# A change to a kernel

A Trainium2 kernel in Tile for eight cores. Each change is traced through the code before it is run; then its result is given, and at the end why.

## The inputs

From the reference program:

~~~python
D_MODEL = 2048
BATCH = 1
SEQ = 256
DEPTH = 1
FOX_HEADS = 8
FOX_HEAD_DIM = 128
FOX_BLOCK = 128
GDN_HEADS = 8
GDN_HEAD_DIM = 128
GDN_CONV = 4
GDN_CHUNK = 64
MLSTM_HEADS = 8
MLSTM_QK_DIM = 64
MLSTM_V_DIM = 128
MLSTM_CHUNK = 64
D_FF = 5632
FFN_CONV = 3
N_BRANCH = 3
EPS = 1e-6
FOX_W = FOX_HEADS * FOX_HEAD_DIM
GDN_W = GDN_HEADS * GDN_HEAD_DIM
MLSTM_QK_W = MLSTM_HEADS * MLSTM_QK_DIM
MLSTM_V_W = MLSTM_HEADS * MLSTM_V_DIM
IN_SPLITS = (
    ("fox_q", FOX_W), ("fox_k", FOX_W), ("fox_v", FOX_W), ("fox_f", FOX_HEADS),
    ("gdn_qkv", 3 * GDN_W), ("gdn_z", GDN_W), ("gdn_b", GDN_HEADS), ("gdn_a", GDN_HEADS),
    ("ml_q", MLSTM_QK_W), ("ml_k", MLSTM_QK_W), ("ml_v", MLSTM_V_W),
    ("ml_i", MLSTM_HEADS), ("ml_f", MLSTM_HEADS), ("ml_o", MLSTM_V_W),
    ("gate", N_BRANCH * D_MODEL),
)
D_IN = sum(w for _, w in IN_SPLITS)
kernel_name = "hybrid_fox_gdn_mlstm_convffn"
~~~

## The kernel

This version passes the check below. Parts that the changes do not touch are left out, as marked.

~~~python
from concourse import mybir
import concourse.bass as bass
from concourse.masks import make_identity
BF = mybir.dt.bfloat16
F32 = mybir.dt.float32
A = mybir.AluOpType
AF = mybir.ActivationFunctionType
X = mybir.AxisListType.X
EPS = 1e-6
GROUP = [list(range(8))]
AX = ("core_a", "core_b", "hbm")
NEG = -1e30
def input_shard_spec():
    return {
        "x": (None, None, AX),
        "norm_mix_g": (None, AX),
        "fox_f_bias": (None, AX),
        "gdn_a_log": (None, AX),
        "gdn_dt_bias": (None, AX),
        "ml_i_bias": (None, AX),
        "ml_f_bias": (None, AX),
        "w_fox_proj": (None, None, AX),
        "w_gdn_proj": (None, None, AX),
        "w_ml_proj": (None, None, AX),
        "w_out": (None, None, AX),
        "w_down": (None, None, AX),
        "norm_ffn_g": (None, AX),
        "norm_final_g": (AX,),
    }
def kernel(tc, ins, outs):
    nc = tc.nc
    with tc.sbuf_pool(name="wt", bufs=1) as wt, tc.sbuf_pool(name="sb", bufs=1) as sb, \
            tc.sbuf_pool(name="rot", bufs=2) as rot, \
            tc.psum_pool(name="mm", bufs=3) as pmm, tc.psum_pool(name="sm", bufs=5) as psm, \
            tc.manual_schedule(engines={mybir.EngineType.PE}):
        body(tc, nc, ins, outs, wt, sb, rot, pmm, psm)
def body(tc, nc, ins, outs, wt, sb, rot, pmm, psm):
    V, S, G, T = nc.vector, nc.scalar, nc.gpsimd, nc.tensor
    pid = nc.partition_id()
    x = ins["x"][0]
    w_in = ins["w_in"][0]
    w_up = ins["w_up"][0]
    def mmp(shape=(128, 256), dt=F32):
        return pmm.tile(list(shape), dt, name="mmt", tag="mm")
    def smp(shape, dt=F32):
        return psm.tile(list(shape), dt, name="smt", tag="sm")
    def ag(dst, src, stream):
        with tc.collective(replica_groups=GROUP, shared_outs=[dst], sems=1, stream=stream) as cc:
            (recv,) = cc.sems
            nd = len(src.shape)
            names = "abcd"[: nd - 1]
            pat = "R p " + " ".join(names) + " -> S p R " + " ".join(names)
            inc = cc.remote_dma_broadcast_einops(dst, src, remote_sem=recv, repeat=pat)
            cc.wait_inc(recv, 16, acquire=[dst])
    xsl = sb.tile([128, 2, 256], BF, name="xsl")
    nc.sync.dma_start(out=xsl[:], in_=x.rearrange("(t p) c -> p t c", p=128))
    sga = sb.tile([2, 128], BF, name="sga")
    nc.scalar.dma_start(out=sga[:], in_=ins["norm_mix_g"][0].rearrange("(k p) -> k p", p=128))
    wz = sb.tile([128, 256], BF, name="wz")
    V.memset(wz[:], 0.0)
    idf = sb.tile([128, 128], F32, name="idf")
    make_identity(nc, idf[:])
    idb = sb.tile([128, 128], BF, name="idb")
    V.tensor_copy(out=idb[:], in_=idf[:])
    stg = sb.tile([64, 128], BF, name="stg")
    V.memset(stg[:], 0.0)
    dum = sb.tile([1, 1], F32, name="dum")
    V.memset(dum[:], 0.0)
    S.activation(out=dum[:], in_=dum[:], func=AF.Tanh)
    cw = ins["gdn_conv_w"][0].rearrange("j (t c) -> j t c", t=3)
    for j in range(4):
        nc.scalar.dma_start(out=stg[16 + 3 * j:19 + 3 * j, :], in_=cw[j, :, bass.ds(pid * 128, 128)])
    prm = sb.tile([128, 6], BF, name="prm")
    V.memset(prm[:], 0.0)
    for i, n in ((4, "ml_f_bias"), (2, "gdn_dt_bias"), (5, "gdn_a_log"), (0, "fox_f_bias"), (3, "ml_i_bias")):
        nc.gpsimd.dma_start(out=prm[:, i:i + 1], in_=ins[n][0:1, 0:1].partition_broadcast(128).rearrange("a b c -> a (b c)"))
    sgb = sb.tile([6, 128], BF, name="sgb")
    wk = w_in.rearrange("(k p) c -> p k c", p=128)
    chain = []
    def bulk(out, in_, depth=2):
        i = nc.sync.dma_start(out=out, in_=in_)
        if len(chain) >= depth:
            tc.add_manual_dep(i.ins, chain[-depth].ins.name,
                              mybir.DependencyInfo(mybir.DependencyClass.Sync, mybir.DependencyReason.DATA),
                              reason="bound the loads in flight")
        chain.append(i)
    def wload(name, parts):
        n = sum(p[1] for p in parts)
        t = wt.tile([128, 16, n], BF, name=name, tag=name)
        o = 0
        for off, w in parts:
            bulk(t[:, :, o:o + w], wk[:, :, bass.ds(pid * w + off, w)])
            o += w
        return t
    w_gk = wload("w_gk", [(3080 + 1024, 128)])
    goff = pid * 1024 + (pid + 5) // 8 * 8 + (pid + 4) // 8 * 1024 + (pid + 2) // 8 * 1040 + (pid + 1) // 8 * 16
    w_grp = [wt.tile([128, 2, 16, 256], BF, name=f"w_grp{i}", tag=f"grp{i}") for i in range(2)]
    wsa = sb.tile([128, 16, 40], BF, name="wsa")
    for i in range(4):
        for hf in range(2):
            bulk(w_grp[i // 2][:, i % 2, hf * 8:hf * 8 + 8], wk[:, hf * 8:hf * 8 + 8, bass.ds(goff + 256 * i, 256)])
        if i == 0:
            nc.sync.dma_start(out=stg[28:29, :], in_=ins["gdn_norm_g"][0:1, :])
            nc.sync.dma_start(out=stg[29:30, :], in_=ins["ml_norm_g"][0:1, :])
            nc.sync.dma_start(out=stg[36:38, :], in_=ins["norm_ffn_g"][0].rearrange("(k p) -> k p", p=128))
            nc.sync.dma_start(out=wsa[:, :, 0:8], in_=wk[:, :, 3072:3080])
            nc.sync.dma_start(out=wsa[:, :, 8:24], in_=wk[:, :, 7176:7192])
            nc.sync.dma_start(out=wsa[:, :, 24:40], in_=wk[:, :, 9240:9256])
    w_qk = wload("w_qk", [(7192, 64), (7704, 64)])
    gb = ins["gate_bias"][0].rearrange("(b c) -> b c", b=3)
    for b in range(3):
        nc.sync.dma_start(out=sgb[2 * b:2 * b + 2, :],
                          in_=gb[b, bass.ds(pid * 256, 256)].rearrange("(j p) -> j p", p=128))
    BO = (2, 0, 1)
    w_gate = {b: wload(f"w_gate{b}", [(10280 + 2048 * b, 256)]) for b in BO}
    w_pr = {}
    for b in BO:
        n = ("w_fox_proj", "w_gdn_proj", "w_ml_proj")[b]
        t = wt.tile([128, 8, 256], BF, name=n + "_t", tag=f"prj{b}")
        bulk(t[:], ins[n][0].rearrange("(k p) c -> p k c", p=128))
        w_pr[b] = t
    w_o = wt.tile([128, 16, 256], BF, name="w_o", tag="xt")
    for h in range(2):
        bulk(w_o[:, h * 8:h * 8 + 8, :], ins["w_out"][0][h * 1024:(h + 1) * 1024, :].rearrange("(k p) c -> p k c", p=128))
    wuk = w_up.rearrange("(k p) c -> p k c", p=128)
    wua = wt.tile([128, 16, 2, 256], BF, name="wua", tag="grp0")
    for kk in range(2):
        for h in range(2):
            bulk(wua[:, kk * 8:(kk + 1) * 8, h, :], wuk[:, kk * 8:(kk + 1) * 8, bass.ds(pid * 704 + 5632 * h, 256)])
    wub = [wt.tile([128, 8, 2, 384], BF, name=f"wub{kk}", tag=("grp1", "wub1")[kk]) for kk in range(2)]
    wmx = wt.tile([128, 16, 128], BF, name="wmx", tag="w_qk")
    def load_wub(kk):
        for h in range(2):
            bulk(wub[kk // 2][:, kk % 2 * 4:kk % 2 * 4 + 4, h, :],
                 wuk[:, kk * 4:(kk + 1) * 4, bass.ds(pid * 704 + 5632 * h + 256, 384)])
    load_wub(0)
    load_wub(1)
    def wu(k, h, i):
        if i < 2:
            return wua[:, k, h, i * 128:(i + 1) * 128]
        return wub[k // 8][:, k % 8, h, (i - 2) * 128:(i - 1) * 128]
    fst = sb.tile([36, 128], BF, name="fst")
    V.memset(fst[:], 0.0)
    fcw = ins["ffn_conv_w"][0].rearrange("j (h c) -> j h c", h=2)
    for j in range(3):
        for h in range(2):
            r0 = (j * 2 + h) * 6
            nc.sync.dma_start(out=fst[r0:r0 + 5, :],
                                in_=fcw[j, h, bass.ds(pid * 704, 640)].rearrange("(a p) -> a p", p=128))
            nc.sync.dma_start(out=fst[r0 + 5:r0 + 6, h * 64:h * 64 + 64],
                                in_=fcw[j, h:h + 1, bass.ds(pid * 704 + 640, 64)])
    gfin = sb.tile([128, 256], BF, name="gfin")
    nc.sync.dma_start(out=gfin[:], in_=ins["norm_final_g"][:].partition_broadcast(128))
    wps = smp([128, 256])
    def warm(n):
        for _ in range(n):
            T.matmul(wps[:], lhsT=wz[:, 0:128], rhs=wz[:], start=True, stop=True)
    warm(9)
    gps0 = smp([128, 2], BF)
    T.transpose(gps0[:], sga[:], idb[0:2, 0:2])
    gmix = sb.tile([128, 2], F32, name="gmx")
    V.tensor_copy(out=gmix[:], in_=gps0[:])
    xm32 = sb.tile([128, 258], F32, name="xm")
    xm = xm32[:, 0:256].bitcast(BF)
    xa = wt.tile([128, 8, 258], F32, name="xa", tag="xT")
    xsp = pmm.tile([128, 2, 256], BF, name="xps", tag="mm")
    for j in range(2):
        for t in range(2):
            T.transpose(xsp[:, j, t * 128:(t + 1) * 128], xsl[:, t, j * 128:(j + 1) * 128], idb[:])
        V.tensor_scalar(out=xm[:, j * 256:(j + 1) * 256], in0=xsp[:, j, :], scalar1=gmix[:, j:j + 1], scalar2=None, op0=A.mult)
    junk = sb.tile([128, 256], BF, name="junk")
    for t in range(2):
        S.activation(out=junk[:], in_=xsl[:, t, :], func=AF.Square, accum_out=xm32[:, 256 + t:257 + t])
    xsT = sb.tile([128, 2, 256], F32, name="xsT")
    S.activation(out=xsT[:], in_=xsp[:], func=AF.Copy)
    ag(xa[:], xm32[:], "x")
    def xTk(k, lo=0, n=256):
        b = k % 2 * 128
        return xa[:, k // 2, b + lo // 2:b + (lo + n) // 2].bitcast(BF)
    warm(24)
    onesf = sb.tile([128, 128], F32, name="onesf")
    V.memset(onesf[:], 1.0)
    halfn = sb.tile([128, 8], F32, name="halfn")
    V.memset(halfn[:], -0.5)
    rstd = sb.tile([128, 2], F32, name="rstd")
    V.tensor_reduce(out=rstd[:], in_=xa[:, :, 256:258].rearrange("p r t -> p t r"), axis=X, op=A.add)
    V.tensor_scalar(out=rstd[:], in0=rstd[:], scalar1=1.0 / 2048, scalar2=EPS, op0=A.mult, op1=A.add)
    G.tensor_tensor(out=rstd[:], in0=rstd[:], in1=halfn[:, 0:2], op=A.pow)
    hrstd = sb.tile([128, 2], F32, name="hrstd")
    V.tensor_scalar(out=hrstd[:], in0=rstd[:], scalar1=0.5, scalar2=None, op0=A.mult)
    def bcast(dst, col2):
        ps = smp([128, 2, 128])
        for t in range(2):
            T.matmul(ps[:, t, :], lhsT=col2[:, t:t + 1].to_broadcast([128, 128]), rhs=idf[:], start=True, stop=True)
        V.tensor_copy(out=dst, in_=ps[:].rearrange("p a b -> p (a b)"))
    def proj_T(ps, w, c0, cn):
        for k in range(16):
            T.matmul(ps, lhsT=w[:, k, c0:c0 + cn], rhs=xTk(k), start=(k == 0), stop=(k == 15))
    def proj_tok(ps, w, t, n):
        for k in range(16):
            T.matmul(ps, lhsT=xTk(k, t * 128, 128), rhs=w(k), start=(k == 0), stop=(k == 15))
    def filler():
        for h in range(8):
            ps = mmp()
            for k in range(16):
                T.matmul(ps[:], lhsT=w_grp[h // 4][:, h // 2 % 2, k, h % 2 * 128:h % 2 * 128 + 128], rhs=xTk(k),
                         start=(k == 0), stop=(k == 15))
                if k == 15:
                    V.tensor_tensor(out=snd[:, h, :], in0=ps[:], in1=rb[:], op=A.mult)
                    if h == 7:
                        with tc.collective(replica_groups=GROUP, shared_outs=[rcv[:]], sems=1, stream="a2a") as cc:
                            (recv,) = cc.sems
                            cc.remote_dma_broadcast_einops(rcv[:], snd[:], remote_sem=recv, rearrange="R p S f -> S p R f")
                            cc.wait_inc(recv, 16, acquire=[rcv[:]])
                yield
        ps = mmp()
        for k in range(16):
            T.matmul(ps[:], lhsT=w_qk[:, k, :], rhs=xTk(k), start=(k == 0), stop=(k == 15))
            if k == 15:
                V.tensor_tensor(out=mq[:], in0=ps[0:64, :], in1=rb[0:64, :], op=A.mult)
                V.tensor_tensor(out=mk[:], in0=ps[64:128, :], in1=rb[64:128, :], op=A.mult)
            yield
        for b in BO:
            for j in range(2):
                ps = mmp()
                for k in range(16):
                    T.matmul(ps[:], lhsT=w_gate[b][:, k, j * 128:(j + 1) * 128], rhs=xTk(k), start=(k == 0), stop=(k == 15))
                    if k == 15:
                        gt = rot.tile([128, 256], F32, name="gt", tag="f256", bufs=5)
                        V.tensor_tensor(out=gt[:], in0=ps[:], in1=rb[:], op=A.mult)
                        i = b * 2 + j
                        S.activation(out=thg[:, i, :], in_=gt[:], func=AF.Tanh, scale=0.5, bias=hgb[:, i:i + 1])
                    yield
    snd = wt.tile([128, 8, 256], BF, name="snd", tag="w_gk")
    rcv = wt.tile([128, 8, 256], BF, name="rcv")
    mq = sb.tile([64, 256], BF, name="mq")
    mk = sb.tile([64, 256], BF, name="mk")
    thg = sb.tile([128, 6, 256], BF, name="thg", tag="thg")
    fl = filler()
    given = [0]
    def fill(n):
        for _ in range(n):
            if next(fl, 1) is None:
                given[0] += 1
    def fill_to(n):
        fill(max(0, n - given[0]))
    ps = mmp()
    proj_T(ps[:], w_gk, 0, 128)
    rb = sb.tile([128, 256], F32, name="rb")
    bcast(rb[:], rstd[:])
    xk = sb.tile([128, 256], BF, name="xk")
    V.tensor_tensor(out=xk[:], in0=ps[:], in1=rb[:], op=A.mult)
    pps = smp([128, 64], BF)
    T.transpose(pps[:], stg[:], idb[0:64, 0:64])
    par = sb.tile([128, 64], F32, name="par")
    V.tensor_copy(out=par[:], in_=pps[:])
    diag = sb.tile([128, 12, 128], BF, name="diag")
    def mkdiag(ti, eng):
        for j in range(ti, 12, 3):
            eng.tensor_scalar(out=diag[:, j, :], in0=idb[:], scalar1=par[:, 16 + j:17 + j], scalar2=None, op0=A.mult)
    mkdiag(1, V)
    u = {}
    def conv_silu(nm, src, ti):
        cv = smp([128, 256])
        for j in (3, 2, 1, 0):
            T.matmul(cv[:, 3 - j:256], lhsT=diag[:, j * 3 + ti, :], rhs=src[:, 0:253 + j], start=(j == 3), stop=(j == 0))
        th = rot.tile([128, 256], F32, name="th", tag="f256", bufs=5)
        S.activation(out=th[:], in_=cv[:], func=AF.Tanh, scale=0.5)
        uu = sb.tile([128, 256], BF, name="u" + nm)
        V.scalar_tensor_tensor(out=uu[:], in0=th[:], scalar=1.0, in1=cv[:], op0=A.add, op1=A.mult)
        u[nm] = uu
    def rnorm(nm):
        ssp = smp([128, 2])
        sq = rot.tile([128, 256], BF, name="sq")
        S.activation(out=sq[:], in_=u[nm][:], func=AF.Square)
        for t in range(2):
            T.matmul(ssp[:, t:t + 1], lhsT=sq[:, t * 128:(t + 1) * 128], rhs=onesb[:, 0:1], start=True, stop=True)
        rn = sb.tile([128, 2], F32, name="rn" + nm)
        V.tensor_scalar(out=rn[:], in0=ssp[:], scalar1=4 * EPS, scalar2=None, op0=A.add)
        G.tensor_tensor(out=rn[:], in0=rn[:], in1=halfn[:, 0:2], op=A.pow)
        return rn[:]
    onesb = sb.tile([128, 128], BF, name="onesb")
    V.memset(onesb[:], 1.0)
    zeros = sb.tile([128, 256], F32, name="zeros")
    V.memset(zeros[:], 0.0)
    I32 = mybir.dt.int32
    ii = sb.tile([128, 2, 128], I32, name="ii")
    G.iota(ii[:, 0, :], pattern=[[1, 128]], base=0, channel_multiplier=0)
    G.iota(ii[:, 1, :], pattern=[[0, 128]], base=0, channel_multiplier=1)
    fi = sb.tile([128, 2, 128], F32, name="fi")
    V.tensor_copy(out=fi[:], in_=ii[:])
    xr = sb.tile([128, 128], F32, name="xr")
    V.tensor_tensor(out=ii[:, 0, :], in0=ii[:, 0, :], in1=ii[:, 1, :], op=A.bitwise_xor)
    V.tensor_copy(out=xr[:], in_=ii[:, 0, :])
    up = sb.tile([128, 128], F32, name="up")
    V.tensor_tensor(out=up[:], in0=fi[:, 0, :], in1=fi[:, 1, :], op=A.is_ge)
    sup = sb.tile([128, 128], F32, name="sup")
    V.tensor_tensor(out=sup[:], in0=fi[:, 0, :], in1=fi[:, 1, :], op=A.is_gt)
    slo = sb.tile([128, 128], F32, name="slo")
    V.tensor_tensor(out=slo[:], in0=fi[:, 0, :], in1=fi[:, 1, :], op=A.is_lt)
    fill_to(16)
    conv_silu("k", xk, 1)
    sm = sb.tile([128, 2, 5, 8], F32, name="smg")
    for t in range(2):
        ps = smp([128, 40])
        proj_tok(ps[:], lambda k: wsa[:, k, :], t, 40)
        V.tensor_scalar(out=sm[:, t].rearrange("p a b -> p (a b)"), in0=ps[:], scalar1=rstd[:, t:t + 1], scalar2=None, op0=A.mult)
    pre = sb.tile([128, 2, 5], F32, name="pre")
    V.tensor_copy(out=pre[:].unsqueeze(3), in_=sm[:, :, :, bass.ds(pid, 1)])
    for t in range(2):
        V.tensor_tensor(out=pre[:, t, :], in0=pre[:, t, :], in1=prm[:, 0:5], op=A.add)
    sgn = sb.tile([128, 5], F32, name="sgn")
    V.memset(sgn[:], -1.0)
    V.memset(sgn[:, 1:4], 1.0)
    yy = sb.tile([128, 2, 5], F32, name="yy")
    for t in range(2):
        V.tensor_tensor(out=yy[:, t, :], in0=pre[:, t, :], in1=sgn[:], op=A.mult)
    ab = sb.tile([128, 10], F32, name="ab")
    yf = yy[:].rearrange("p a b -> p (a b)")
    V.scalar_tensor_tensor(out=ab[:], in0=yf, scalar=-1.0, in1=yf, op0=A.mult, op1=A.min)
    S.activation(out=ab[:], in_=ab[:], func=AF.Exp)
    ea = sb.tile([128, 1], F32, name="ea")
    S.activation(out=ea[:], in_=prm[:, 5:6], func=AF.Exp)
    S.activation(out=ab[:], in_=ab[:], func=AF.Ln, bias=1.0)
    sp = sb.tile([128, 2, 5], F32, name="sp")
    V.scalar_tensor_tensor(out=sp[:].rearrange("p a b -> p (a b)"), in0=yf, scalar=0.0, in1=ab[:], op0=A.max, op1=A.add)
    gg = sb.tile([128, 2], F32, name="gg")
    V.tensor_scalar(out=gg[:], in0=sp[:, :, 2], scalar1=ea[:], scalar2=-1.0, op0=A.mult, op1=A.mult)
    thb = sb.tile([128, 2], F32, name="thb")
    S.activation(out=thb[:], in_=pre[:, :, 1], func=AF.Tanh, scale=0.5)
    beta = sb.tile([128, 2], F32, name="beta")
    V.tensor_scalar(out=beta[:], in0=thb[:], scalar1=1.0, scalar2=0.5, op0=A.add, op1=A.mult)
    hbeta = sb.tile([128, 2], F32, name="hbeta")
    V.tensor_scalar(out=hbeta[:], in0=beta[:], scalar1=0.5, scalar2=None, op0=A.mult)
    fill_to(32)
    rk = rnorm("k")
    cmask = sb.tile([128, 128], BF, name="cmask")
    V.tensor_scalar(out=cmask[:], in0=sup[:], scalar1=NEG, scalar2=None, op0=A.mult)
    lm = sb.tile([128, 7, 128], BF, name="lm")
    gk = [sb.tile([128, 128], BF, name=f"gk{i}") for i in range(2)]
# ... lines 341 to 343 left out
        V.scalar_tensor_tensor(out=g0[:], in0=xr[:], scalar=float(1 << k), in1=slo[:], op0=A.is_ge, op1=A.mult)
        V.tensor_tensor(out=lm[:, k, :], in0=g1[:], in1=g0[:], op=A.subtract)
    lmT0 = sb.tile([128, 128], F32, name="lmT0")
    V.scalar_tensor_tensor(out=lmT0[:], in0=xr[:], scalar=1.0, in1=sup[:], op0=A.is_equal, op1=A.mult)
    V.tensor_scalar(out=lmT0[:], in0=lmT0[:], scalar1=-1.0, scalar2=None, op0=A.mult)
    mmask = sb.tile([128, 3, 128], F32, name="mmask")
    V.tensor_scalar(out=mmask[:, 0, :], in0=up[:], scalar1=0.125, scalar2=None, op0=A.mult)
    V.memset(mmask[:, 1, :], 0.125)
    V.tensor_scalar(out=mmask[:, 2, :], in0=up[:], scalar1=0.125, scalar2=None, op0=A.mult)
    fill_to(58)
    gps = smp([128, 4])
    T.matmul(gps[:, 0:2], lhsT=up[:], rhs=gg[:], start=True, stop=True)
    T.matmul(gps[:, 2:4], lhsT=onesf[:], rhs=gg[:], start=True, stop=True)
    gam = sb.tile([128, 4], F32, name="gam")
    V.tensor_copy(out=gam[:], in_=gps[:])
    eg = sb.tile([128, 2], F32, name="eg")
    S.activation(out=eg[:], in_=gam[:, 0:2], func=AF.Exp)
    gl = sb.tile([128, 2], F32, name="gl")
    V.tensor_tensor(out=gl[:], in0=gam[:, 2:4], in1=gam[:, 0:2], op=A.subtract)
    egl = sb.tile([128, 2], F32, name="egl")
    S.activation(out=egl[:], in_=gl[:], func=AF.Exp)
    fill_to(62)
    gbc = smp([128, 2, 128])
    for t in range(2):
        T.matmul(gbc[:, t, :], lhsT=gg[:, t:t + 1].to_broadcast([128, 128]), rhs=up[:], start=True, stop=True)
    egbc = sb.tile([128, 128], F32, name="egbc")
    S.activation(out=egbc[:], in_=gbc[:, 1, :], func=AF.Exp)
    ETi = sb.tile([128, 2, 128], F32, name="ETi")
    ETs = sb.tile([128, 2, 128], F32, name="ETs")
    Es = sb.tile([128, 2, 128], F32, name="Es")
    for t in range(2):
        V.tensor_scalar(out=ETi[:, t, :], in0=gbc[:, t, :], scalar1=gam[:, t:t + 1], scalar2=0.0, op0=A.subtract, op1=A.min)
        V.tensor_scalar(out=Es[:, t, :], in0=gbc[:, t, :], scalar1=gam[:, t:t + 1], scalar2=0.0, op0=A.subtract, op1=A.max)
    S.activation(out=ETi[:], in_=ETi[:], func=AF.Exp)
    S.activation(out=Es[:], in_=Es[:], func=AF.Exp, scale=-1.0)
    for t in range(2):
        G.tensor_tensor(out=ETs[:, t, :], in0=ETi[:, t, :], in1=sup[:], op=A.mult)
        G.tensor_tensor(out=ETi[:, t, :], in0=ETi[:, t, :], in1=up[:], op=A.mult)
        G.tensor_tensor(out=Es[:, t, :], in0=Es[:, t, :], in1=slo[:], op=A.mult)
    rkb = sb.tile([128, 2], F32, name="rkb")
    V.tensor_tensor(out=rkb[:], in0=rk, in1=beta[:], op=A.mult)
    rkbg = sb.tile([128, 2], F32, name="rkbg")
    V.tensor_tensor(out=rkbg[:], in0=rkb[:], in1=eg[:], op=A.mult)
    rkg = sb.tile([128, 2], F32, name="rkg")
    V.tensor_tensor(out=rkg[:], in0=rk, in1=egl[:], op=A.mult)
    vb = sb.tile([128, 2, 128], BF, name="vb")
    kn = sb.tile([128, 2, 2, 128], BF, name="kn")
    kT = sb.tile([128, 2, 2, 128], BF, name="kT")
    kbg = sb.tile([128, 128], BF, name="kbg")
    kg = sb.tile([128, 128], BF, name="kg")
    MT = sb.tile([128, 2, 128], BF, name="MT")
    AT = sb.tile([128, 2, 128], BF, name="AT")
    TU = [None, None]
    hg2 = sb.tile([128, 2], F32, name="hg2")
    V.tensor_scalar(out=hg2[:], in0=par[:, 36:38], scalar1=0.5, scalar2=None, op0=A.mult)
    hgn = sb.tile([128, 1], F32, name="hgn")
    V.tensor_scalar(out=hgn[:], in0=par[:, 28:29], scalar1=0.5, scalar2=None, op0=A.mult)
    fill_to(70)
    for c in range(2):
        kp = smp([128, 128], BF)
        T.transpose(kp[:], u["k"][:, c * 128:(c + 1) * 128], idb[:])
        V.tensor_scalar(out=kn[:, c, 0, :], in0=kp[:], scalar1=rk[:, c:c + 1], scalar2=None, op0=A.mult)
        S.activation(out=kn[:, c, 1, :], in_=kp[:], func=AF.Copy, scale=rkb[:, c:c + 1])
        if c == 0:
            S.activation(out=kg[:], in_=kp[:], func=AF.Copy, scale=rkg[:, c:c + 1])
        else:
            S.activation(out=kbg[:], in_=kp[:], func=AF.Copy, scale=rkbg[:, c:c + 1])
    fill_to(78)
    for c in range(2):
        kp2 = smp([128, 2, 128], BF)
        T.transpose(kp2[:, 0, :], kn[:, c, 0, :], idb[:])
        T.transpose(kp2[:, 1, :], kn[:, c, 1, :], idb[:])
        V.tensor_copy(out=kT[:, c], in_=kp2[:])
    fill_to(84)
    for c in range(2):
        knT, kbT = kT[:, c, 0, :], kT[:, c, 1, :]
        mp = smp([128, 2, 128])
        T.matmul(mp[:, 0, :], lhsT=knT, rhs=kbT, start=True, stop=True)
        T.matmul(mp[:, 1, :], lhsT=kbT, rhs=knT, start=True, stop=True)
        V.tensor_tensor(out=MT[:, c, :], in0=mp[:, 0, :], in1=ETs[:, c, :], op=A.mult)
        M1 = rot.tile([128, 128], F32, name="M1")
        V.tensor_tensor(out=M1[:], in0=mp[:, 1, :], in1=Es[:, c, :], op=A.mult)
        tu = rot.tile([128, 2, 128], BF, name=f"tu{c}")
        t0 = rot.tile([128, 2, 128], F32, name="t0", tag="f256", bufs=5)
        V.tensor_tensor(out=t0[:, 0, :], in0=M1[:], in1=lm[:, 0, :], op=A.mult)
        G.tensor_tensor(out=t0[:, 1, :], in0=MT[:, c, :], in1=lmT0[:], op=A.mult)
        V.tensor_tensor(out=tu[:, 0, :], in0=t0[:, 0, :], in1=idf[:], op=A.add)
        G.tensor_tensor(out=tu[:, 1, :], in0=t0[:, 1, :], in1=idf[:], op=A.add)
        TU[c] = tu
    fill(8)
    for k in range(1, 7):
        pn = [None, None]
        for c in range(2):
            p1 = smp([128, 128])
            T.matmul(p1[:], lhsT=MT[:, c, :], rhs=TU[c][:, 0, :], start=True, stop=True)
            pn[c] = rot.tile([128, 128], BF, name=f"pn{c}")
            V.tensor_tensor(out=pn[c][:], in0=p1[:], in1=lm[:, k, :], op=A.mult)
        fill(4)
        for c in range(2):
            tu = TU[c]
            nt = rot.tile([128, 2, 128], BF, name=f"tu{c}")
            if k < 6:
                p2 = smp([128, 128])
                T.matmul(p2[:], lhsT=tu[:, 1, :], rhs=idb[:], start=True, stop=False)
                T.matmul(p2[:], lhsT=tu[:, 1, :], rhs=pn[c][:], start=False, stop=True)
                S.activation(out=nt[:, 0, :], in_=p2[:], func=AF.Copy)
            p3 = smp([128, 128])
            T.matmul(p3[:], lhsT=pn[c][:], rhs=tu[:, 1, :], start=True, stop=True)
            V.tensor_tensor(out=nt[:, 1, :], in0=p3[:], in1=tu[:, 1, :], op=A.add)
            TU[c] = nt
        fill(4)
    TT = [TU[0][:, 1, :], TU[1][:, 1, :]]
    wp = smp([128, 128])
    T.matmul(wp[:], lhsT=kbg[:], rhs=TT[1], start=True, stop=True)
    wT = sb.tile([128, 128], BF, name="wT")
    S.activation(out=wT[:], in_=wp[:], func=AF.Copy, scale=-1.0)
# ... lines 460 to 462 left out
    hgb = sb.tile([128, 6], F32, name="hgb")
    gbp = smp([128, 6], BF)
    T.transpose(gbp[:], sgb[:], idb[0:6, 0:6])
    V.tensor_scalar(out=hgb[:], in0=gbp[:], scalar1=0.5, scalar2=None, op0=A.mult)
    fill_to(146)
    ybr = [wt.tile([128, 8, 256], BF, name=f"ybr{b}", tag=f"ybr{b}") for b in range(3)]
    ymy = [sb.tile([128, 256], BF, name=f"ymy{b}") for b in range(3)]
    def gdn():
# ... lines 471 to 473 left out
        tz = rot.tile([128, 256], F32, name="tz", tag="f256", bufs=5)
        S.activation(out=tz[:], in_=rcv[:, 5, :], func=AF.Tanh, scale=0.5)
        zs = sb.tile([128, 256], F32, name="zs")
        V.scalar_tensor_tensor(out=zs[:], in0=tz[:], scalar=1.0, in1=rcv[:, 5, :], op0=A.add, op1=A.mult)
# ... lines 478 to 483 left out
        vn = sb.tile([128, 2, 128], BF, name="vn")
        p = smp([128, 128])
        T.matmul(p[:], lhsT=TT[0], rhs=vb[:, 0, :], start=True, stop=True)
        V.tensor_copy(out=vn[:, 0, :], in_=p[:])
        rq = rnorm("q")
        crq = sb.tile([128, 2], F32, name="crq")
        V.tensor_scalar(out=crq[:], in0=rq, scalar1=128.0 ** -0.5, scalar2=None, op0=A.mult)
        qgT = sb.tile([128, 128], BF, name="qgT")
        G.tensor_tensor(out=qgT[:], in0=u["q"][:, 128:256], in1=egbc[:], op=A.mult)
# ... lines 493 to 495 left out
        s1 = sb.tile([128, 128], BF, name="s1")
        V.tensor_copy(out=s1[:], in_=s1p[:])
# ... lines 498 to 500 left out
        V.tensor_tensor(out=AT[:], in0=ap_[:], in1=ETi[:], op=A.mult)
# ... lines 502 to 505 left out
        V.tensor_copy(out=vn[:, 1, :], in_=p[:])
# ... lines 507 to 524 left out
    def mlstm():
# ... lines 526 to 529 left out
        nF = sb.tile([128, 2], F32, name="nF")
        V.tensor_copy(out=nF[:], in_=fp[:])
        ac = sb.tile([128, 2], F32, name="ac")
        V.tensor_tensor(out=ac[:], in0=nF[:], in1=pre[:, :, 3], op=A.add)
# ... lines 534 to 537 left out
        Mb = sb.tile([128, 256], F32, name="Mb")
        V.tensor_tensor_scan(out=Mb[:], data0=abp[:].rearrange("p a b -> p (a b)"), data1=zeros[:], initial=0.0, op0=A.max, op1=A.max)
# ... lines 540 to 543 left out
        em = sb.tile([128, 2], F32, name="em")
        V.tensor_tensor(out=em[:], in0=nF[:], in1=mcp[:], op=A.subtract)
        S.activation(out=em[:], in_=em[:], func=AF.Exp)
        WT = sb.tile([128, 384], F32, name="WT")
        V.tensor_scalar(out=WT[:, 0:256], in0=Mb[:], scalar1=ac[:, 0:1], scalar2=0.0, op0=A.subtract, op1=A.max)
        V.tensor_scalar(out=WT[:, 256:384], in0=Mb[:, 128:256], scalar1=ac[:, 1:2], scalar2=0.0, op0=A.subtract, op1=A.max)
        S.activation(out=WT[:], in_=WT[:], func=AF.Exp, scale=-1.0)
        G.tensor_tensor(out=WT[:], in0=WT[:], in1=mmask[:].rearrange("p a b -> p (a b)"), op=A.mult)
# ... lines 552 to 555 left out
        smT = sb.tile([128, 384], BF, name="smT")
        V.tensor_tensor(out=smT[:], in0=qk[:], in1=WT[:], op=A.mult)
        vaug = sb.tile([128, 2, 130], BF, name="vaug")
        V.memset(vaug[:, :, 128:130], 1.0)
        tho = sb.tile([128, 2, 128], F32, name="tho")
# ... lines 561 to 564 left out
        V.tensor_copy(out=vaug[:, :, 0:128], in_=mvp[:, 0:2, :])
        S.activation(out=tho[:], in_=mvp[:, 2:4, :], func=AF.Tanh, scale=0.5)
        yield
        y = [None, None]
        for t in range(2):
# ... lines 570 to 575 left out
            dn = rot.tile([128, 1], F32, name="dn")
# ... lines 577 to 579 left out
            tt = rot.tile([128, 128], F32, name="tt")
# ... lines 581 to 589 left out
        V.tensor_scalar(out=ymy[2][:], in0=ytp[:].rearrange("p a b -> p (a b)"), scalar1=par[:, 29:30], scalar2=None, op0=A.mult)
        ag(ybr[2][:], ymy[2][:], "m")
        yield
    fsp = sb.tile([128, 2], F32, name="fsp")
    V.tensor_scalar(out=fsp[:], in0=sp[:, :, 0], scalar1=128.0 ** 0.5, scalar2=None, op0=A.mult)
    def fox():
# ... lines 596 to 599 left out
        pT = sb.tile([128, 3, 128], BF, name="pT")
        pes = [None, None]
        for t in range(2):
# ... lines 603 to 609 left out
            if t == 1:
                T.matmul(sp_[:, 128:256], lhsT=qs, rhs=fkT[:, 128:256], start=True, stop=False)
                T.matmul(sp_[:, 128:256], lhsT=idb[:], rhs=cmask[:], start=False, stop=False)
                T.matmul(sp_[:, 128:256], lhsT=f0, rhs=onesf[:], start=False, stop=False)
                T.matmul(sp_[:, 128:256], lhsT=f1, rhs=up[:], start=False, stop=True)
            mx = rot.tile([128, 1], F32, name="mx")
            V.tensor_reduce(out=mx[:], in_=sp_[:, 0:n], axis=X, op=A.max)
            V.tensor_scalar(out=mx[:], in0=mx[:], scalar1=-sc, scalar2=None, op0=A.mult)
            pe = rot.tile([128, 256], BF, name="pe")
            rs = rot.tile([128, 1], F32, name="rs")
            S.activation(out=pe[:, 0:n], in_=sp_[:, 0:n], func=AF.Exp, scale=sc, bias=mx[:], accum_out=rs[:])
            V.reciprocal(out=rs[:], in_=rs[:])
            V.tensor_scalar(out=pe[:, 0:n], in0=pe[:, 0:n], scalar1=rs[:], scalar2=None, op0=A.mult)
            pes[t] = pe
            yield
        fv = sb.tile([128, 2, 128], BF, name="fv")
        fvp = smp([128, 2, 128], BF)
        for t in range(2):
            T.transpose(fvp[:, t, :], rcv[:, 2, t * 128:(t + 1) * 128], idb[:])
        V.tensor_copy(out=fv[:], in_=fvp[:])
        yield
        pp = smp([128, 3, 128], BF)
        T.transpose(pp[:, 0, :], pes[0][:, 0:128], idb[:])
        T.transpose(pp[:, 1, :], pes[1][:, 0:128], idb[:])
        T.transpose(pp[:, 2, :], pes[1][:, 128:256], idb[:])
        V.tensor_copy(out=pT[:], in_=pp[:])
        yield
# ... lines 637 to 640 left out
        V.tensor_copy(out=ymy[0][:], in_=yp[:].rearrange("p a b -> p (a b)"))
        ag(ybr[0][:], ymy[0][:], "f")
        yield
    chains = [gdn(), mlstm(), fox()]
    while chains:
        for c in list(chains):
            try:
                next(c)
            except StopIteration:
                chains.remove(c)
                continue
            fill(3)
    fill(1000)
    xsg = sb.tile([128, 2, 256], F32, name="xsg")
    for j in range(2):
        G.tensor_scalar(out=xsg[:, j, :], in0=xsT[:, j, :], scalar1=par[:, 36 + j:37 + j], scalar2=None, op0=A.mult)
    ysl = sb.tile([128, 2, 2, 128], BF, name="ysl")
    yall = wt.tile([128, 2, 8, 2, 128], BF, name="yall", tag="yall")
    acc = {}
    def branch(b, t):
        ts_ = slice(t * 128, (t + 1) * 128)
        ps = mmp((128, 2, 128))
# ... lines 663 to 665 left out
        gy = rot.tile([128, 2, 128], F32, name=f"gy{b}{t}", tag="hp", bufs=3)
        V.scalar_tensor_tensor(out=gy[:], in0=thg[:, b * 2:b * 2 + 2, ts_], scalar=1.0, in1=ps[:], op0=A.add, op1=A.mult)
        if b == BO[0]:
            acc[t] = gy
        elif b == BO[1]:
            a2 = rot.tile([128, 2, 128], F32, name=f"ga{t}", tag="c0", bufs=3)
            V.tensor_tensor(out=a2[:], in0=gy[:], in1=acc[t][:], op=A.add)
            acc[t] = a2
        else:
            V.tensor_tensor(out=ysl[:, t], in0=gy[:], in1=acc[t][:], op=A.add)
            ag(yall[:, t], ysl[:, t], f"y{t}")
    for t in range(2):
        for b in BO:
            branch(b, t)
    x2g = sb.tile([128, 2, 2, 128], BF, name="x2g")
    x2 = sb.tile([128, 2, 256], F32, name="x2")
    ssq = smp([128, 2])
    x2a = wt.tile([128, 2, 8, 2, 128], BF, name="x2a", tag="xT")
    for t in range(2):
        ts_ = slice(t * 128, (t + 1) * 128)
        pj = []
        for j in range(2):
            ps = mmp((128, 128))
            pj.append(ps)
            for k in range(16):
                T.matmul(ps[:], lhsT=w_o[:, k, j * 128:(j + 1) * 128], rhs=yall[:, t, k // 2, k % 2, :], start=(k == 0), stop=(k == 15))
            x2i = V.scalar_tensor_tensor(out=x2g[:, t, j, :], in0=ps[:], scalar=hg2[:, j:j + 1], in1=xsg[:, j, ts_], op0=A.mult, op1=A.add)
        ag(x2a[:, t], x2g[:, t], f"x{t}")
        for j in range(2):
            V.scalar_tensor_tensor(out=x2[:, j, ts_], in0=pj[j][:], scalar=0.5, in1=xsT[:, j, ts_], op0=A.mult, op1=A.add)
    ups = {i: pmm.tile([128, 2, 256], F32, name="upt", tag="mm") for i in range(2)}
    def up01(t, i):
        for h in (1, 0):
            for k in range(16):
                T.matmul(ups[i][:, h, t * 128:(t + 1) * 128], lhsT=wu(k, h, i), rhs=x2a[:, t, k // 2, k % 2, :],
                         start=(k == 0), stop=(k == 15))
    fps = smp([128, 36], BF)
    T.transpose(fps[:], fst[:], idb[0:36, 0:36])
    fw = sb.tile([128, 3, 2, 6], F32, name="fw")
    fpv = fps[:].rearrange("p (a b c) -> p a b c", a=3, b=2)
    V.tensor_scalar(out=fw[:, :, 0, :], in0=fpv[:, :, 0, :], scalar1=0.5, scalar2=None, op0=A.mult)
    V.tensor_copy(out=fw[:, :, 1, :], in_=fpv[:, :, 1, :])
    dacc = [psm.tile([128, 256], F32, name=f"dacc{t}", tag="sm") for t in range(2)]
    def resid(t):
        for j in range(2):
            T.matmul(dacc[t][:, j * 128:(j + 1) * 128], lhsT=x2[:, j, t * 128:(t + 1) * 128], rhs=idf[:], start=(j == 0), stop=False)
# ... lines 712 to 714 left out
    x2q = sb.tile([128, 2, 256], F32, name="x2q", tag="x2q")
    S.activation(out=x2q[:], in_=x2[:], func=AF.Square)
    for t in range(2):
        for j in range(2):
            T.matmul(ssq[:, t:t + 1], lhsT=x2q[:, j, t * 128:(t + 1) * 128], rhs=onesf[:, 0:1], start=(j == 0), stop=(j == 1))
    ssm = sb.tile([128, 2], F32, name="ssm")
    ssi = V.tensor_copy(out=ssm[:], in_=ssq[:])
    ssa = sb.tile([128, 8, 2], F32, name="ssa")
    ag(ssa[:], ssm[:], "ss")
    r2 = sb.tile([128, 2], F32, name="r2")
    V.tensor_reduce(out=r2[:], in_=ssa[:].rearrange("p r t -> p t r"), axis=X, op=A.add)
    V.tensor_scalar(out=r2[:], in0=r2[:], scalar1=1.0 / 2048, scalar2=EPS, op0=A.mult, op1=A.add)
    r2i = G.tensor_tensor(out=r2[:], in0=r2[:], in1=halfn[:, 0:2], op=A.pow)
    chain.append(x2i)
    chain.append(x2i)
    load_wub(2)
    load_wub(3)
    for h in range(2):
        bulk(wmx[:, :, h * 64:(h + 1) * 64], wuk[:, :, bass.ds(pid * 704 + 5632 * h + 640, 64)])
    wd = []
    wdr = ins["w_down"][0].rearrange("(r f) c -> f r c", r=8)
    for i in range(6):
        n = 128 if i < 5 else 64
        if i % 2 == 0:
            wd2 = wt.tile([128, 2, 8, 256], BF, name=f"wd{i}", tag=f"w_gate{BO[i // 2]}")
        t = wd2[:, i % 2]
        bulk(t[0:n], wdr[i * 128:i * 128 + n, :, :])
        wd.append(t)
    up01(0, 1)
    up01(1, 0)
    up01(1, 1)
    r2b = sb.tile([128, 256], F32, name="r2b")
    bcast(r2b[:], r2[:])
    def conv(ps, taps, lo, n):
        hp = rot.tile([128, 258], F32, name="hp", tag="hp", bufs=3)
        s = slice(lo, lo + n)
        V.memset(hp[s, 0:2], 0.0)
        V.tensor_tensor(out=hp[s, 2:258], in0=ps[s, :], in1=r2b[s, :], op=A.mult)
        c0 = rot.tile([128, 256], F32, name="c0", tag="c0", bufs=3)
        S.activation(out=c0[s, :], in_=hp[s, 0:256], func=AF.Copy, scale=taps(0)[s, :])
        V.scalar_tensor_tensor(out=c0[s, :], in0=hp[s, 1:257], scalar=taps(1)[s, :], in1=c0[s, :], op0=A.mult, op1=A.add)
        V.scalar_tensor_tensor(out=c0[s, :], in0=hp[s, 2:258], scalar=taps(2)[s, :], in1=c0[s, :], op0=A.mult, op1=A.add)
        return c0
    fw5 = sb.tile([128, 3], F32, name="fw5")
    V.tensor_tensor(out=fw5[:], in0=fw[:, :, 0, 5], in1=fw[:, :, 1, 5], op=A.add)
    has = {}
    def mid_ops(i, cg, cu):
        n, lo = (128, 0) if i < 5 else (64, 64)
        th = rot.tile([128, 256], F32, name="fth", tag="f256", bufs=5)
        S.activation(out=th[lo:lo + n, :], in_=cg[lo:lo + n, :], func=AF.Tanh, scale=0.5)
        sg = rot.tile([128, 256], F32, name="fsg", tag="f256", bufs=5)
        hm = rot.tile([128, 256], BF, name="hm")
# ... lines 767 to 772 left out
        if i % 2 == 0:
            has["t"] = wt.tile([128, 2, 8, 256], BF, name="ha", tag=("xt", "yall", "grp0")[i // 2])
# ... lines 775 to 777 left out
    def up(i):
        if i < 5:
            if i < 2:
                ps = ups[i]
            else:
                ps = pmm.tile([128, 2, 256], F32, name="upt", tag="mm")
# ... lines 784 to 793 left out
    def down(i, t):
        n = 128 if i < 5 else 64
        for r in range(8):
            T.matmul(dacc[t][:], lhsT=has[i][0:n, r, t * 128:(t + 1) * 128], rhs=wd[i][0:n, r, :],
                     start=False, stop=(i == 5 and r == 7))
# ... lines 799 to 803 left out
    ot = wt.tile([128, 2, 8, 256], BF, name="ot", tag="wub1")
    fa2 = wt.tile([128, 2, 8, 129], F32, name="fa2", tag="grp1")
    for t in range(2):
        down(4, t)
        down(5, t)
        fm32 = sb.tile([128, 129], F32, name=f"fm{t}")
        fa = fa2[:, t]
        jk = rot.tile([128, 256], F32, name="jk", tag="f256", bufs=5)
        S.activation(out=jk[:], in_=dacc[t][:], func=AF.Square, accum_out=fm32[:, 128:129])
        V.tensor_tensor(out=fm32[:, 0:128].bitcast(BF), in0=dacc[t][:], in1=gfin[:], op=A.mult)
        ag(fa, fm32[:], f"fin{t}")
        r3 = sb.tile([128, 2], F32, name=f"r3{t}")
        V.tensor_reduce(out=r3[:, 0:1], in_=fa[:, :, 128:129].rearrange("p r t -> p t r"), axis=X, op=A.add)
        V.tensor_scalar(out=r3[:, 0:1], in0=r3[:, 0:1], scalar1=1.0 / 2048, scalar2=EPS, op0=A.mult, op1=A.add)
        G.tensor_tensor(out=r3[:, 1:2], in0=r3[:, 0:1], in1=halfn[:, 0:1], op=A.pow)
# ... lines 819 to 823 left out
def fin_norm(nc, sb, rot, src, c, zs, eps, halfn, nm):
    V, S, G = nc.vector, nc.scalar, nc.gpsimd
    jk = rot.tile([128, 128], F32, name="nj")
    ss = sb.tile([128, 2], F32, name="ss" + nm)
    S.activation(out=jk[:], in_=src[:], func=AF.Square, accum_out=ss[:, 0:1])
    V.tensor_scalar(out=ss[:, 1:2], in0=ss[:, 0:1], scalar1=c, scalar2=c, op0=A.mult, op1=A.mult)
    V.tensor_scalar(out=ss[:, 1:2], in0=ss[:, 1:2], scalar1=1.0 / 128, scalar2=eps, op0=A.mult, op1=A.add)
    G.tensor_tensor(out=ss[:, 1:2], in0=ss[:, 1:2], in1=halfn[:, 0:1], op=A.pow)
    V.tensor_tensor(out=ss[:, 0:1], in0=ss[:, 1:2], in1=c, op=A.mult)
    y = rot.tile([128, 128], BF, name="ny" + nm[0])
    if zs is None:
        V.tensor_scalar(out=y[:], in0=src[:], scalar1=ss[:, 0:1], scalar2=None, op0=A.mult)
    else:
        V.scalar_tensor_tensor(out=y[:], in0=src[:], scalar=ss[:, 0:1], in1=zs, op0=A.mult, op1=A.mult)
    fin_norm.out = y
~~~

## The check

Each version is built for the chip and then run in the instruction-level simulator with its race detector on. The run must end, and the outputs must be finite and agree with the reference within bounds. A version can fail by a data race, a semaphore race, a deadlock, NaN or inf, wrong values, a read of memory that it has not written, or a refusal by the build. The simulator fills memory that was never written with NaN and refuses most reads of bytes that still belong to an earlier tile. Tile gives a tile its slot at its first write; tiles of one tag take their slots in the order in which the code first writes them, while other ready work may be reordered; a deadlock over slots is found when the kernel is built.

## Change 1, to the kernel above

~~~diff
--- before.py
+++ after.py
@@ -12,8 +12,6 @@
 NEG = -1e30
 def input_shard_spec():
     return {
-        "x": (None, None, AX),
-        "norm_mix_g": (None, AX),
         "fox_f_bias": (None, AX),
         "gdn_a_log": (None, AX),
         "gdn_dt_bias": (None, AX),
@@ -52,9 +50,12 @@
             pat = "R p " + " ".join(names) + " -> S p R " + " ".join(names)
             inc = cc.remote_dma_broadcast_einops(dst, src, remote_sem=recv, repeat=pat)
             cc.wait_inc(recv, 16, acquire=[dst])
-    xsl = sb.tile([128, 2, 256], BF, name="xsl")
-    nc.sync.dma_start(out=xsl[:], in_=x.rearrange("(t p) c -> p t c", p=128))
-    sga = sb.tile([2, 128], BF, name="sga")
+    xt = wt.tile([128, 2, 2048], BF, name="xt", tag="xt")
+    for hf in range(2):
+        for t in range(2):
+            (nc.sync, nc.scalar)[t].dma_start(out=xt[:, t, hf * 1024:(hf + 1) * 1024],
+                                              in_=x[t * 128:(t + 1) * 128, hf * 1024:(hf + 1) * 1024])
+    sga = sb.tile([16, 128], BF, name="sga")
     nc.scalar.dma_start(out=sga[:], in_=ins["norm_mix_g"][0].rearrange("(k p) -> k p", p=128))
     wz = sb.tile([128, 256], BF, name="wz")
     V.memset(wz[:], 0.0)
@@ -64,14 +65,14 @@
     V.tensor_copy(out=idb[:], in_=idf[:])
     stg = sb.tile([64, 128], BF, name="stg")
     V.memset(stg[:], 0.0)
-    dum = sb.tile([1, 1], F32, name="dum")
-    V.memset(dum[:], 0.0)
-    S.activation(out=dum[:], in_=dum[:], func=AF.Tanh)
     cw = ins["gdn_conv_w"][0].rearrange("j (t c) -> j t c", t=3)
     for j in range(4):
         nc.scalar.dma_start(out=stg[16 + 3 * j:19 + 3 * j, :], in_=cw[j, :, bass.ds(pid * 128, 128)])
     prm = sb.tile([128, 6], BF, name="prm")
     V.memset(prm[:], 0.0)
+    dum = sb.tile([1, 1], F32, name="dum")
+    V.memset(dum[:], 0.0)
+    S.activation(out=dum[:], in_=dum[:], func=AF.Tanh)
     for i, n in ((4, "ml_f_bias"), (2, "gdn_dt_bias"), (5, "gdn_a_log"), (0, "fox_f_bias"), (3, "ml_i_bias")):
         nc.gpsimd.dma_start(out=prm[:, i:i + 1], in_=ins[n][0:1, 0:1].partition_broadcast(128).rearrange("a b c -> a (b c)"))
     sgb = sb.tile([6, 128], BF, name="sgb")
@@ -92,7 +93,6 @@
             bulk(t[:, :, o:o + w], wk[:, :, bass.ds(pid * w + off, w)])
             o += w
         return t
-    w_gk = wload("w_gk", [(3080 + 1024, 128)])
     goff = pid * 1024 + (pid + 5) // 8 * 8 + (pid + 4) // 8 * 1024 + (pid + 2) // 8 * 1040 + (pid + 1) // 8 * 16
     w_grp = [wt.tile([128, 2, 16, 256], BF, name=f"w_grp{i}", tag=f"grp{i}") for i in range(2)]
     wsa = sb.tile([128, 16, 40], BF, name="wsa")
@@ -100,6 +100,7 @@
         for hf in range(2):
             bulk(w_grp[i // 2][:, i % 2, hf * 8:hf * 8 + 8], wk[:, hf * 8:hf * 8 + 8, bass.ds(goff + 256 * i, 256)])
         if i == 0:
+            w_gk = wload("w_gk", [(3080 + 1024, 128)])
             nc.sync.dma_start(out=stg[28:29, :], in_=ins["gdn_norm_g"][0:1, :])
             nc.sync.dma_start(out=stg[29:30, :], in_=ins["ml_norm_g"][0:1, :])
             nc.sync.dma_start(out=stg[36:38, :], in_=ins["norm_ffn_g"][0].rearrange("(k p) -> k p", p=128))
@@ -122,6 +123,8 @@
     w_o = wt.tile([128, 16, 256], BF, name="w_o", tag="xt")
     for h in range(2):
         bulk(w_o[:, h * 8:h * 8 + 8, :], ins["w_out"][0][h * 1024:(h + 1) * 1024, :].rearrange("(k p) c -> p k c", p=128))
+    xs = sb.tile([128, 2, 256], BF, name="xs")
+    bulk(xs[:], x[:, bass.ds(pid * 256, 256)].rearrange("(t p) c -> p t c", p=128))
     wuk = w_up.rearrange("(k p) c -> p k c", p=128)
     wua = wt.tile([128, 16, 2, 256], BF, name="wua", tag="grp0")
     for kk in range(2):
@@ -156,34 +159,35 @@
         for _ in range(n):
             T.matmul(wps[:], lhsT=wz[:, 0:128], rhs=wz[:], start=True, stop=True)
     warm(9)
-    gps0 = smp([128, 2], BF)
-    T.transpose(gps0[:], sga[:], idb[0:2, 0:2])
-    gmix = sb.tile([128, 2], F32, name="gmx")
+    gps0 = smp([128, 16], BF)
+    T.transpose(gps0[:], sga[:], idb[0:16, 0:16])
+    gmix = sb.tile([128, 16], F32, name="gmx")
     V.tensor_copy(out=gmix[:], in_=gps0[:])
-    xm32 = sb.tile([128, 258], F32, name="xm")
-    xm = xm32[:, 0:256].bitcast(BF)
-    xa = wt.tile([128, 8, 258], F32, name="xa", tag="xT")
-    xsp = pmm.tile([128, 2, 256], BF, name="xps", tag="mm")
-    for j in range(2):
-        for t in range(2):
-            T.transpose(xsp[:, j, t * 128:(t + 1) * 128], xsl[:, t, j * 128:(j + 1) * 128], idb[:])
-        V.tensor_scalar(out=xm[:, j * 256:(j + 1) * 256], in0=xsp[:, j, :], scalar1=gmix[:, j:j + 1], scalar2=None, op0=A.mult)
-    junk = sb.tile([128, 256], BF, name="junk")
-    for t in range(2):
-        S.activation(out=junk[:], in_=xsl[:, t, :], func=AF.Square, accum_out=xm32[:, 256 + t:257 + t])
-    xsT = sb.tile([128, 2, 256], F32, name="xsT")
-    S.activation(out=xsT[:], in_=xsp[:], func=AF.Copy)
-    ag(xa[:], xm32[:], "x")
+    xT = wt.tile([128, 16, 256], BF, name="xT", tag="xT")
+    for k2 in range(8):
+        ps = (pmm if k2 % 2 else psm).tile([128, 2, 2, 128], BF, name="xps", tag="mm" if k2 % 2 else "sm")
+        for kk in range(2):
+            for t in range(2):
+                k = k2 * 2 + kk
+                T.transpose(ps[:, kk, t, :], xt[:, t, k * 128:(k + 1) * 128], idb[:])
+            src = ps[:, kk].rearrange("p a b -> p (a b)")
+            if k % 3 == 2:
+                S.activation(out=xT[:, k, :], in_=src, func=AF.Copy, scale=gmix[:, k:k + 1])
+            else:
+                V.tensor_scalar(out=xT[:, k, :], in0=src, scalar1=gmix[:, k:k + 1], scalar2=None, op0=A.mult)
+    ssx = sb.tile([128, 2, 2], F32, name="ssx")
+    junk = sb.tile([128, 1024], BF, name="junk", tag="thg")
+    for hf in range(2):
+        for t in range(2):
+            S.activation(out=junk[:], in_=xt[:, t, hf * 1024:(hf + 1) * 1024], func=AF.Square, accum_out=ssx[:, hf, t:t + 1])
     def xTk(k, lo=0, n=256):
-        b = k % 2 * 128
-        return xa[:, k // 2, b + lo // 2:b + (lo + n) // 2].bitcast(BF)
-    warm(24)
+        return xT[:, k, lo:lo + n]
     onesf = sb.tile([128, 128], F32, name="onesf")
     V.memset(onesf[:], 1.0)
     halfn = sb.tile([128, 8], F32, name="halfn")
     V.memset(halfn[:], -0.5)
     rstd = sb.tile([128, 2], F32, name="rstd")
-    V.tensor_reduce(out=rstd[:], in_=xa[:, :, 256:258].rearrange("p r t -> p t r"), axis=X, op=A.add)
+    V.tensor_tensor(out=rstd[:], in0=ssx[:, 0, :], in1=ssx[:, 1, :], op=A.add)
     V.tensor_scalar(out=rstd[:], in0=rstd[:], scalar1=1.0 / 2048, scalar2=EPS, op0=A.mult, op1=A.add)
     G.tensor_tensor(out=rstd[:], in0=rstd[:], in1=halfn[:, 0:2], op=A.pow)
     hrstd = sb.tile([128, 2], F32, name="hrstd")
@@ -201,6 +205,8 @@
             T.matmul(ps, lhsT=xTk(k, t * 128, 128), rhs=w(k), start=(k == 0), stop=(k == 15))
     def filler():
         for h in range(8):
+            if h == 1:
+                bcast(rb[:], rstd[:])
             ps = mmp()
             for k in range(16):
                 T.matmul(ps[:], lhsT=w_grp[h // 4][:, h // 2 % 2, k, h % 2 * 128:h % 2 * 128 + 128], rhs=xTk(k),
@@ -244,10 +250,10 @@
                 given[0] += 1
     def fill_to(n):
         fill(max(0, n - given[0]))
+    rb = sb.tile([128, 256], F32, name="rb")
+    fill(32)
     ps = mmp()
     proj_T(ps[:], w_gk, 0, 128)
-    rb = sb.tile([128, 256], F32, name="rb")
-    bcast(rb[:], rstd[:])
     xk = sb.tile([128, 256], BF, name="xk")
     V.tensor_tensor(out=xk[:], in0=ps[:], in1=rb[:], op=A.mult)
     pps = smp([128, 64], BF)
@@ -298,13 +304,12 @@
     V.tensor_tensor(out=sup[:], in0=fi[:, 0, :], in1=fi[:, 1, :], op=A.is_gt)
     slo = sb.tile([128, 128], F32, name="slo")
     V.tensor_tensor(out=slo[:], in0=fi[:, 0, :], in1=fi[:, 1, :], op=A.is_lt)
-    fill_to(16)
-    conv_silu("k", xk, 1)
     sm = sb.tile([128, 2, 5, 8], F32, name="smg")
     for t in range(2):
         ps = smp([128, 40])
         proj_tok(ps[:], lambda k: wsa[:, k, :], t, 40)
         V.tensor_scalar(out=sm[:, t].rearrange("p a b -> p (a b)"), in0=ps[:], scalar1=rstd[:, t:t + 1], scalar2=None, op0=A.mult)
+    conv_silu("k", xk, 1)
     pre = sb.tile([128, 2, 5], F32, name="pre")
     V.tensor_copy(out=pre[:].unsqueeze(3), in_=sm[:, :, :, bass.ds(pid, 1)])
     for t in range(2):
@@ -332,7 +337,7 @@
     V.tensor_scalar(out=beta[:], in0=thb[:], scalar1=1.0, scalar2=0.5, op0=A.add, op1=A.mult)
     hbeta = sb.tile([128, 2], F32, name="hbeta")
     V.tensor_scalar(out=hbeta[:], in0=beta[:], scalar1=0.5, scalar2=None, op0=A.mult)
-    fill_to(32)
+    fill_to(44)
     rk = rnorm("k")
     cmask = sb.tile([128, 128], BF, name="cmask")
     V.tensor_scalar(out=cmask[:], in0=sup[:], scalar1=NEG, scalar2=None, op0=A.mult)
@@ -350,7 +355,7 @@
     V.tensor_scalar(out=mmask[:, 0, :], in0=up[:], scalar1=0.125, scalar2=None, op0=A.mult)
     V.memset(mmask[:, 1, :], 0.125)
     V.tensor_scalar(out=mmask[:, 2, :], in0=up[:], scalar1=0.125, scalar2=None, op0=A.mult)
-    fill_to(58)
+    fill_to(76)
     gps = smp([128, 4])
     T.matmul(gps[:, 0:2], lhsT=up[:], rhs=gg[:], start=True, stop=True)
     T.matmul(gps[:, 2:4], lhsT=onesf[:], rhs=gg[:], start=True, stop=True)
@@ -362,7 +367,7 @@
     V.tensor_tensor(out=gl[:], in0=gam[:, 2:4], in1=gam[:, 0:2], op=A.subtract)
     egl = sb.tile([128, 2], F32, name="egl")
     S.activation(out=egl[:], in_=gl[:], func=AF.Exp)
-    fill_to(62)
+    fill_to(80)
     gbc = smp([128, 2, 128])
     for t in range(2):
         T.matmul(gbc[:, t, :], lhsT=gg[:, t:t + 1].to_broadcast([128, 128]), rhs=up[:], start=True, stop=True)
@@ -398,7 +403,7 @@
     V.tensor_scalar(out=hg2[:], in0=par[:, 36:38], scalar1=0.5, scalar2=None, op0=A.mult)
     hgn = sb.tile([128, 1], F32, name="hgn")
     V.tensor_scalar(out=hgn[:], in0=par[:, 28:29], scalar1=0.5, scalar2=None, op0=A.mult)
-    fill_to(70)
+    fill_to(88)
     for c in range(2):
         kp = smp([128, 128], BF)
         T.transpose(kp[:], u["k"][:, c * 128:(c + 1) * 128], idb[:])
@@ -408,13 +413,13 @@
             S.activation(out=kg[:], in_=kp[:], func=AF.Copy, scale=rkg[:, c:c + 1])
         else:
             S.activation(out=kbg[:], in_=kp[:], func=AF.Copy, scale=rkbg[:, c:c + 1])
-    fill_to(78)
+    fill_to(96)
     for c in range(2):
         kp2 = smp([128, 2, 128], BF)
         T.transpose(kp2[:, 0, :], kn[:, c, 0, :], idb[:])
         T.transpose(kp2[:, 1, :], kn[:, c, 1, :], idb[:])
         V.tensor_copy(out=kT[:, c], in_=kp2[:])
-    fill_to(84)
+    fill_to(102)
     for c in range(2):
         knT, kbT = kT[:, c, 0, :], kT[:, c, 1, :]
         mp = smp([128, 2, 128])
@@ -649,8 +654,14 @@
             except StopIteration:
                 chains.remove(c)
                 continue
-            fill(3)
+            fill(3 if len(chains) > 1 else 6)
     fill(1000)
+    xsp = smp([128, 2, 2, 128], BF)
+    for j in range(2):
+        for t in range(2):
+            T.transpose(xsp[:, j, t, :], xs[:, t, j * 128:(j + 1) * 128], idb[:])
+    xsT = sb.tile([128, 2, 256], F32, name="xsT")
+    V.tensor_copy(out=xsT[:], in_=xsp[:].rearrange("p j t c -> p j (t c)"))
     xsg = sb.tile([128, 2, 256], F32, name="xsg")
     for j in range(2):
         G.tensor_scalar(out=xsg[:, j, :], in0=xsT[:, j, :], scalar1=par[:, 36 + j:37 + j], scalar2=None, op0=A.mult)
@@ -724,7 +735,8 @@
     r2 = sb.tile([128, 2], F32, name="r2")
     V.tensor_reduce(out=r2[:], in_=ssa[:].rearrange("p r t -> p t r"), axis=X, op=A.add)
     V.tensor_scalar(out=r2[:], in0=r2[:], scalar1=1.0 / 2048, scalar2=EPS, op0=A.mult, op1=A.add)
-    r2i = G.tensor_tensor(out=r2[:], in0=r2[:], in1=halfn[:, 0:2], op=A.pow)
+    S.activation(out=r2[:], in_=r2[:], func=AF.Ln)
+    S.activation(out=r2[:], in_=r2[:], func=AF.Exp, scale=-0.5)
     chain.append(x2i)
     chain.append(x2i)
     load_wub(2)
~~~

### Trace

1. The diff, hunk by hunk.
 - `input_shard_spec`: `x` and `norm_mix_g` are no longer sharded, so each core gets the whole [256, 2048] and [2048].
 - `xsl` becomes `xt` [128, 2, 2048] BF in `wt`, tag "xt", with four loads on two queues; `sga` becomes [16, 128].
 - `dum` moves below `prm`.
 - `w_gk` load moves into the `i == 0` arm of the `w_grp` loop (tag "w_gk").
 - `xs` [128, 2, 256] is added as a bulk load after `w_o`.
 - The gather of `xa` goes. `xT` (tag "xT") is built locally from 8 PSUM tiles alternating "sm" and "mm"; `ssx` is new; `junk` takes tag "thg"; `warm(24)` goes.
 - `rstd` is summed from `ssx`.
 - `filler` gains `if h == 1: bcast(rb[:], rstd[:])`.
 - `rb` is made earlier, `fill(32)` now precedes `proj_T(ps[:], w_gk, 0, 128)`, and the old `bcast` there goes.
 - `fill_to` numbers change; `conv_silu` moves after the `sm` loop.
 - The chain loop fills 3 or 6; `xsT` is rebuilt from `xs` through `xsp`.
 - `r2` uses Ln then Exp with scale -0.5.

2. Input shapes. `x[t*128:(t+1)*128, hf*1024:...]` fills `xt[:, t, ...]`; t = 0, 1 and hf = 0, 1 cover all 4096 elements per partition. `sga` takes 2048 = 16 x 128, matching `"(k p) -> k p"`. The transpose uses `idb[0:16, 0:16]`, giving [128, 16]. All of this matches.

3. Tag "xt". `xt` is 2·2048·2 = 8192 bytes and `w_o` is 16·256·2 = 8192 bytes. First writes follow code order: `xt`, `w_o`, later `ha`. `w_o` waits for the 32 transposes and four Square reads of `xt`. Does any of those need something queued behind `w_o`? They need only `xt`, `gmix`, `idb` and PSUM slots, so the slot frees.

4. `xT` build. k2 = 0 takes "sm", k2 = 1 "mm", ... k2 = 7 "mm". Each tile is 2·2·128·2 = 1024 bytes, inside a 2 KiB bank. `xT[:, k, :]` is written for k = 0..15: k = 2, 5, 8, 11, 14 on ScalarE, the rest on VectorE. With 5 "sm" slots (`wps`, `gps0`, then four `xps`), the sixth user takes `wps`'s slot, free after `warm(9)`. With 3 "mm" slots, the fourth user waits for k2 = 1's two drains. Those depend only on `gmix` and the transposes.

5. `ssx` and `rstd`. Each of four Square passes accumulates into `ssx[:, hf, t:t+1]`; the sum over hf gives [128, 2]. `junk` (2048 bytes) sits in tag "thg" before `thg` (6·256·2 = 3072 bytes); nobody reads it, and `thg` is first written far later. Values are sums over 2048 elements, scaled by 1/2048, as needed.

6. The filler and `w_gk`'s slot. `snd` shares tag "w_gk" with bufs=1. Previously `proj_T` on `w_gk` preceded the filler; now `fill(32)` comes first. Question: does `snd`'s first write, which waits for `w_gk` to be released, block PE before `proj_T`? PE is in program order: h = 0 takes "mm" slot 1, `bcast` takes one "sm" slot, h = 1 takes "mm" slot 2, `proj_T` takes slot 3. The four `xps` tiles in "mm" drain without `snd`. So PE reaches `proj_T` with exactly three slots, `w_gk` is read and released, and `snd` can then be written. Tight, yet no cycle arises from this alone.

7. Who writes `rb` before its first read? Run `fill(32)` by hand.
 - Calls 1 to 15: h = 0, the test `h == 1` is false, matmuls k = 0..14.
 - Call 16: k = 15, matmul, then `V.tensor_tensor(out=snd[:, h, :], in0=ps[:], in1=rb[:], op=A.mult)` with h = 0. This reads all of `rb`.
 - Call 17: h = 1, now `bcast(rb[:], rstd[:])` runs; its `V.tensor_copy(out=dst, ...)` is the first write of `rb`.
 - Call 32: h = 1, k = 15, reads `rb` after it is written.
 The line before `fill(32)` is only `rb = sb.tile([128, 256], F32, name="rb")`, which writes nothing. The removed `bcast(rb[:], rstd[:])` stood before every filler call; it was the writer for h = 0.

8. Can anything order the write ahead of that read? Dependencies are taken from the order of the traced instructions, so the later copy into `rb` is a write after the read: the tracker holds it behind the h = 0 multiply rather than before it. No other line names `rb` earlier. The read in call 16 therefore finds a tile without a prior write, and without a slot, since the slot comes with the first write. The operand would be unwritten memory, NaN in the simulator if it got that far, in `snd[:, 0, :]`, which the all-to-all sends on.

9. Remaining places. `xk` reads `rb` after call 17, so it is written by then. `conv_silu("k")` still follows `mkdiag(1, V)` and `xk`. `fill_to(44)` onward exceed 32 given and stay under the 128 + 16 + 96 = 240 items. `xsp` is 1024 bytes in "sm"; `xsT` is written before `xsg` reads it. `xs` is a bulk load read only at `xsp`. Ln then Exp with scale -0.5 gives the -0.5 power of a positive mean; fine. Net SBUF growth is small. Lines of gdn, mlstm, fox, branch and mid_ops are partly left out and are not judged.

10. Weighing. The certain fault is the read of `rb` at h = 0 before the `bcast` at h = 1; it is in trace order and does not depend on the schedule. It should be met first as a read of never-written memory. If the read is let through, NaN would follow; a deadlock over an unallocated tile or a build refusal is a lesser possibility. The forecast is a failure by an unwritten read.

Verdict before the run: it reads memory that it has not written, or goes out of bounds (chance of passing: 4 in 100).

### Result

The version read memory that it had not written, or went out of bounds.

~~~text
concourse.bass_interp.WorkerFailure: Worker process crashed during simulation: 1 (exit code 1), 2 (exit code 1), 4 (exit code 1), 5 (exit code 1), 6 (exit code 1), 7 (exit code 1)
Worker 1 raised RuntimeError: Attempt to read data for sbuf tensor rb_313 (id: 47) accessed memory that's uninitialized
(The other workers' errors are in this exception's `raised`, and on stderr.)
~~~

## Trying a fix

Step 7 already found this: `rb_313` in worker 1's message is `rb`, read by the h = 0 multiply at filler call 16, one call before `bcast` first writes it. Moving `bcast` behind the last h = 0 matmul keeps the deferral and supplies the write.

~~~diff
--- before.py
+++ after.py
@@ -206,6 +206,4 @@
     def filler():
         for h in range(8):
-            if h == 1:
-                bcast(rb[:], rstd[:])
             ps = mmp()
             for k in range(16):
@@ -213,4 +211,6 @@
                          start=(k == 0), stop=(k == 15))
                 if k == 15:
+                    if h == 0:
+                        bcast(rb[:], rstd[:])
                     V.tensor_tensor(out=snd[:, h, :], in0=ps[:], in1=rb[:], op=A.mult)
                     if h == 7:
~~~

The copy into `rb` now precedes all its readers. `bcast` takes an "sm" bank while h = 0 holds an "mm" bank; h = 0, h = 1 and `proj_T` still fit three "mm" slots before `snd` needs `w_gk`'s slot. A hidden risk is `hgb`: 102 + 8 + 48 = 158 calls precede its write, and call 160 reads it. That passes unless left-out lines fill two or more, so a pass is likely. Chance of passing: 84 in 100.

The patched version passed the check.

The run confirms the cause and passes the whole check, though not on a chip. The patch cures the fault and keeps PE's order as change 1 had it: `bcast`'s matmuls still stand between those of h = 0 and h = 1. Calling `bcast` before `fill(32)` would also do, but would put the wait for `rstd` ahead of them. `snd` needs `w_gk`'s slot already at call 16, before h = 1 and `proj_T`; that write waits for `proj_T`'s matmuls, which the third "mm" slot lets through. The forecast's count to `hgb` assumes that left-out lines fill nothing; the pass shows only that the write comes in time.

## Why change 1 failed

Two rules decide it. Tile takes dependencies from traced order, so an earlier read cannot wait for a later writer; and the simulator refuses a VectorE instruction's read of SBUF bytes that were never written. Before the change, `bcast(rb[:], rstd[:])` stood ahead of every filler call and protected the multiply of each h.

A chip would be harmed too, though this was not run there: the multiply would scale `snd[:, 0, :]` by whatever SBUF held, and the all-to-all, whose pattern is `R p S f -> S p R f`, would send that slice from every core to the one core at S = 0.

The trace in hindsight. The forecast was right. Step 7 decided it, and its count of 16 yields per h holds.

Step 10 put the unwritten read first and kept NaN, a deadlock or a build refusal as lesser possibilities; the result settles that the build passed and the read itself was refused. Step 8's remark that the tile is without a slot at that read did not decide anything: the message names a placed SBUF tensor, so what counted was the missing write.

Step 6 finds room in "mm" for h = 0, h = 1 and `proj_T` once the `xps` tiles have drained, which agrees with bufs=3. Its conclusion of no cycle is borne out by the patched version, which keeps that order. Step 9's 128 + 16 + 96 = 240 recounts correctly. Its "Net SBUF growth is small" is false: by the printed tiles the use shrinks. `xsl`, `xm` and the old `junk` free 1024 + 1032 + 512 = 2568 bytes per partition, while `xs`, `ssx` and the wider `gmix` add 1024 + 16 + 56 = 1096, and the new `junk` fits in the slot of `thg`. The verdict did not rest on it.

To carry over. When a helper that writes a shared tile is moved into a generator, step the generator by hand to its first read of that tile and check that the write is traced before it, on the first trip as well as the later ones.
